# A change to a kernel

A Trainium2 kernel in Tile. Each change is traced through the code before it is run; then its result is given, and at the end why.

## The inputs

From the reference program:

~~~python
D_MODEL = 1024
BATCH = 1
SEQ = 1024
DEPTH = 1
DEC_BATCH = 8
DEC_SEQ = 8
PAST_LEN = 2048
PAGE_SIZE = 128
HEAD_DIM = 64
MIX_WIDTH = D_MODEL
GROUP_WIDTH = MIX_WIDTH // 4
RET_HEADS = GROUP_WIDTH // HEAD_DIM
RET_CHUNK = 128
ATTN_HEADS = GROUP_WIDTH // HEAD_DIM
ATTN_KV_HEADS = ATTN_HEADS // 2
ATTN_GROUP = ATTN_HEADS // ATTN_KV_HEADS
WINDOW = 128
ATTN_BLOCK = WINDOW
CONF_CH = GROUP_WIDTH
CONF_WIDTH = 31
SC_CH = GROUP_WIDTH
SC_WIDTH = 3
D_FF = 4 * D_MODEL
IN_WIDTH = 4 * GROUP_WIDTH + (ATTN_HEADS + 2 * ATTN_KV_HEADS) * HEAD_DIM + 2 * CONF_CH + 3 * SC_CH
EPS = 1e-6
kernel_name = 'hybrid_parallel_headgroup_decoder_step'
_drawn_inputs = setup_inputs
def setup_inputs(seed: int = 0) -> dict:
    key = jax.random.key(seed)
    ks = jax.random.split(key, 24)
    wb = min(WINDOW, PAST_LEN)
    def nrm(k, shape, s):
        return jax.random.normal(k, shape, jnp.float32) * s
    return {
        'x_prompt': nrm(ks[0], (BATCH, SEQ, D_MODEL), 1.0),
        'x_sample': nrm(ks[1], (DEC_BATCH, DEC_SEQ, D_MODEL), 1.0),
        'c_prompt': nrm(ks[2], (BATCH, D_MODEL), 1.0),
        'c_sample': nrm(ks[3], (DEC_BATCH, D_MODEL), 1.0),
        'state_ret': nrm(ks[4], (DEPTH, DEC_BATCH, RET_HEADS, HEAD_DIM, HEAD_DIM), 0.5),
        'cache_swa_k': nrm(ks[5], (DEPTH, DEC_BATCH, wb, ATTN_KV_HEADS, HEAD_DIM), 1.0),
        'cache_swa_v': nrm(ks[6], (DEPTH, DEC_BATCH, wb, ATTN_KV_HEADS, HEAD_DIM), 1.0),
        'state_conf': nrm(ks[7], (DEPTH, DEC_BATCH, CONF_WIDTH - 1, CONF_CH), 0.5),
        'state_sconv': nrm(ks[8], (DEPTH, DEC_BATCH, SC_WIDTH - 1, SC_CH), 1.0),
        'ada_w': nrm(ks[9], (DEPTH, D_MODEL, 6 * D_MODEL), 0.5 * D_MODEL ** -0.5),
        'ada_b': nrm(ks[10], (DEPTH, 6 * D_MODEL), 0.02),
        'norm1_g': 1.0 + nrm(ks[11], (DEPTH, D_MODEL), 0.02),
        'norm2_g': 1.0 + nrm(ks[12], (DEPTH, D_MODEL), 0.02),
        'w_in': nrm(ks[13], (DEPTH, D_MODEL, IN_WIDTH), D_MODEL ** -0.5),
        'q_norm_g': 1.0 + nrm(ks[14], (DEPTH, HEAD_DIM), 0.02),
        'k_norm_g': 1.0 + nrm(ks[15], (DEPTH, HEAD_DIM), 0.02),
        'attn_sinks': nrm(ks[16], (DEPTH, ATTN_HEADS), 0.5),
        'conf_dw': nrm(ks[17], (DEPTH, CONF_WIDTH, CONF_CH), CONF_WIDTH ** -0.5),
        'conf_ln_g': 1.0 + nrm(ks[18], (DEPTH, CONF_CH), 0.02),
        'conf_ln_b': nrm(ks[19], (DEPTH, CONF_CH), 0.02),
        'sconv_dw': nrm(ks[20], (DEPTH, SC_WIDTH, SC_CH), SC_WIDTH ** -0.5),
        'w_out': nrm(ks[21], (DEPTH, MIX_WIDTH, D_MODEL), MIX_WIDTH ** -0.5),
        'w_ff1': nrm(ks[22], (DEPTH, D_MODEL, D_FF), D_MODEL ** -0.5),
        'w_ff2': nrm(ks[23], (DEPTH, D_FF, D_MODEL), D_FF ** -0.5),
    }
def setup_inputs(seed=0):
    import zlib
    import numpy as np
    out = dict(_drawn_inputs(seed))
    spreads = {}
    factors = {'norm2_g': 6.314,
     'q_norm_g': 200.0,
     'k_norm_g': 29.382,
     'attn_sinks': 64.0,
     'conf_ln_g': 30.42,
     'conf_ln_b': 31.283,
     'state_sconv': 3.05}
    for name, (base, spread) in spreads.items():
        noise = np.random.default_rng([zlib.crc32(name.encode()), seed]).standard_normal(out[name].shape)
        drawn = base * np.exp(spread * noise) if base else spread * noise
        out[name] = jnp.asarray(drawn.astype(out[name].dtype))
    for name, factor in factors.items():
        out[name] = (out[name] * factor).astype(out[name].dtype)
    return out
~~~

## The kernel

This version passes the check below. Parts that the changes do not touch are left out, as marked.

~~~python
from contextlib import ExitStack
import numpy as np
import concourse.bass as bass
import concourse.tile as tile
from concourse import mybir
from concourse._compat import with_exitstack
F32 = mybir.dt.float32
F32R = mybir.dt.float32r
AF = mybir.ActivationFunctionType
ALU = mybir.AluOpType
AX = mybir.AxisListType
PSUM = bass.MemoryType.PSUM
P = 128
D = 1024
NT = 1088
SEQ = 1024
NB = 8
NS = 8
FF = 4096
EPS = 1e-6
CH = [(0, 384), (384, 384), (768, 320)]
PROMPT = [384, 384, 256]
G = 4
NEG = -1.0e30
MA, MB, MC, MD = 0, 2, 4, 6
IN_BLOCKS = (
# ... lines 27 to 43 left out
def mixed_rows():
    rows = list(range(256))
    for g in range(2):
        for kv in range(2):
            s = 256 + (kv * 2 + g) * 64
            rows += range(s, s + 64)
    return np.array(rows + list(range(512, 1024)))
def pack(parts):
    at, where = 0, {}
    for name, a in parts:
        where[name] = (at, a.shape[1])
        at += a.shape[1]
    out = np.zeros((P, at), np.float32)
    for name, a in parts:
        s, n = where[name]
        out[: a.shape[0], s : s + n] = a
    return out, where
def shape_constants():
# ... lines 62 to 66 left out
    def decay(n, lg):
        d = np.arange(n, dtype=f)[None, :] - np.arange(n, dtype=f)[:, None]
        return np.where(d >= 0, np.exp(np.maximum(d, 0) * lg), 0.0) * 0.125
# ... lines 70 to 75 left out
    def qdec(n, reps):
        out = np.zeros((P, 2, n * reps))
        for hh in range(2):
            for pr in range(2):
                out[hh * 64 : hh * 64 + 64, pr] = np.tile(np.exp((np.arange(n) + 1.0) * logg[2 * pr + hh]), reps)
        return out
    kdec = np.exp((P - 1.0 - np.arange(P))[:, None] * logg[None]) * 0.125
    kdec_s = np.tile(np.exp((7.0 - np.arange(8))[:, None] * logg[None]), (NB, 1)) * 0.125
# ... lines 84 to 98 left out
    bias_s = np.tile(bias_s, (4, 1))
# ... lines 100 to 109 left out
OUT_ORDER = (4, 5, 2, 3, 6, 7, 0, 1)
@with_exitstack
def decoder_step(ctx: ExitStack, tc: tile.TileContext, A, O, where):
    nc = tc.nc
    ACT, DVE, POOL = nc.scalar, nc.vector, nc.gpsimd
    class PE:
        @staticmethod
        def matmul(*args, **kw):
            return tc.keep_in_program_order(nc.tensor.matmul(*args, **kw))
        @staticmethod
        def transpose(*args, **kw):
            return tc.keep_in_program_order(nc.tensor.transpose(*args, **kw))
    cp = ctx.enter_context(tc.tile_pool(name="cp", bufs=1))
    hp = ctx.enter_context(tc.tile_pool(name="hp", bufs=2))
    wp = ctx.enter_context(tc.tile_pool(name="wp", bufs=3))
    pp = ctx.enter_context(tc.tile_pool(name="pp", bufs=1, space=PSUM))
    serial = [0]
    def nm(s):
        serial[0] += 1
        return f"{s}_{serial[0]}"
    def view(t, which, name, rows=P):
        s, n = where[which][name]
        return t[:rows, s : s + n]
    group = {"load": None, "users": []}
    after = mybir.DependencyInfo(mybir.DependencyClass.NoSync, mybir.DependencyReason.DATA)
    def table(name):
        load = ACT.preload_act_table_set(name)
        for n in group["users"]:
            tc.add_manual_dep(load.ins, n, after, reason="table")
        group["load"], group["users"] = load, []
    def act(out, in_, func, **kw):
        i = ACT.activation(out, in_, func, **kw)
        tc.add_manual_dep(i.ins, group["load"].ins.name, after, reason="table")
        group["users"].append(i.ins.name)
    cfirst = cp.tile([P, A["cfirst"].shape[1]], F32, tag="cfirst", name="cfirst")
    ACT.dma_start(cfirst, A["cfirst"])
    first = lambda n: view(cfirst, "cfirst", n)
    csq = cp.tile([P, 3 * P], F32, tag="csq", name="csq")
    ident, bd, cen = (view(csq, "csquare", n) for n in ("ident", "bd", "cen"))
    ones = cp.tile([P, P], F32, tag="ones", name="ones")
    POOL.memset(ones, 1.0 / D)
    g1, g2, ada_b = first("g1"), first("g2"), first("ada_b")
    eps = cp.tile([P, 2], F32, tag="eps", name="eps")
    DVE.memset(eps[:, 0:1], EPS)
    DVE.memset(eps[:, 1:2], EPS / 4)
    mod = cp.tile([P, 48, 9], F32, tag="mod", name="mod")
    a1 = cp.tile([P, 8, 9], F32, tag="a1", name="a1")
    a2 = cp.tile([P, 8, 9], F32, tag="a2", name="a2")
    turn = {"mm": 0, "pm": 0}
    def bank(kind, n=4):
        turn[kind] += 1
        return pp.tile([P, 512], F32, tag=f"{kind}{turn[kind] % n}", name=nm(kind))
    def mm_psum(w):
        return bank("mm")[:, :w]
    misc_banks = [4]
    def misc_psum():
        return bank("pm", misc_banks[0])
    def weight(src, lo_engine):
        raw = wp.tile([P, 1024], F32, tag="w", name=nm("w"), bufs=2)
        nc.sync.dma_start(raw, src)
        return raw, lo_engine
    def weight_split(raw, lo_engine, both=None):
        if both is None:
            hi = wp.tile([P, 1024], F32R, tag="wh", name=nm("wh"), bufs=2)
            lo = wp.tile([P, 1024], F32R, tag="wl", name=nm("wl"), bufs=2)
        else:
            hi, lo = both
        ACT.copy(hi, raw)
        lo_engine.tensor_tensor(out=lo, in0=raw, in1=hi, op=ALU.subtract)
        return hi, lo
    def product(ps, hi, lo, act, ks, w0=lambda n: n * P, span=None):
        n = len(ks)
        for x in range(*(span or (0, n))):
            ah, al = act(ks[x])
            wh, wl = hi[:, w0(x) : w0(x) + P], lo[:, w0(x) : w0(x) + P]
            PE.matmul(ps, wh, ah, start=x == 0, stop=False)
            PE.matmul(ps, wh, al, start=False, stop=False)
            PE.matmul(ps, wl, ah, start=False, stop=x == n - 1)
    def act_chunk(c):
        return [[hp.tile([P, 4, CH[c][1]], F32R, tag=f"{p}{c}", name=nm(f"{p}{c}")) for p in ("hi", "lo")]
                for half in range(2)]
    def act_tiles():
        return [act_chunk(c) for c in range(3)]
    def act_of(tiles, c):
        return lambda k: (tiles[c][k // 4][0][:, k % 4, :], tiles[c][k // 4][1][:, k % 4, :])
    def rstd(ps, w, r, t, e=0):
        ev = EPS if e == 0 else EPS / 4
        act(r, ps, AF.Ln, bias=eps[:, e : e + 1])
        act(r, r, AF.Exp, scale=-0.5)
        DVE.scalar_tensor_tensor(t, ps, ev, r, ALU.add, ALU.mult)
        DVE.scalar_tensor_tensor(t, t, -0.5, r, ALU.mult, ALU.mult)
        DVE.scalar_tensor_tensor(r, t, 1.5, r, ALU.add, ALU.mult)
    def modulated(tiles, c, k, src, r, a, b, t):
        hi, lo = tiles[c][k // 4]
        hi, lo = hi[:, k % 4, :], lo[:, k % 4, :]
        w = PROMPT[c]
        DVE.scalar_tensor_tensor(t[:, :w], src[:, :w], a[:, k, 0:1], r[:, :w], ALU.mult, ALU.mult)
        if k % 2:
            ACT.activation(t[:, :w], t[:, :w], AF.Identity, bias=b[:, k, 0:1])
            ACT.copy(hi[:, :w], t[:, :w])
            POOL.tensor_tensor(out=lo[:, :w], in0=t[:, :w], in1=hi[:, :w], op=ALU.subtract)
        else:
            ACT.activation(hi[:, :w], t[:, :w], AF.Identity, bias=b[:, k, 0:1])
            DVE.scalar_tensor_tensor(lo[:, :w], t[:, :w], b[:, k, 0:1], hi[:, :w], ALU.add, ALU.subtract)
    def modulated_sample(tiles, src, r, a, b, t):
        DVE.tensor_tensor(out=t, in0=src, in1=r.unsqueeze(1).to_broadcast([P, 8, 64]), op=ALU.mult)
        t4 = t.rearrange("p k (b q) -> p k b q", b=NB)
        for x, op in ((a, ALU.mult), (b, ALU.add)):
            DVE.tensor_tensor(out=t4, in0=t4, in1=x[:, :, 1:9].unsqueeze(3).to_broadcast([P, 8, NB, NS]), op=op)
        for half in range(2):
            hi, lo = (y[:, :, PROMPT[2] :] for y in tiles[2][half])
            th = t[:, 4 * half : 4 * half + 4, :]
            ACT.copy(hi, th)
            POOL.tensor_tensor(out=lo, in0=th, in1=hi, op=ALU.subtract)
    with ExitStack() as gctx:
        gp = gctx.enter_context(tc.tile_pool(name="gp", bufs=1))
        M = gp.tile([P, 8, NT], F32, tag="M", name="M")
        cm = gp.tile([P, A["cmix"].shape[1]], F32, tag="cmix", name="cmix")
        ca = gp.tile([P, A["cattn"].shape[1]], F32, tag="cm", name="cattn")
        def tmp(w=384):
            return gp.tile([P, 384], F32, tag="tmp", name=nm("tmp"), bufs=6)[:, :w]
        ct = first("ct").rearrange("p (k n) -> p k n", k=8)
        sc = cp.tile([P, 8, 32], F32, tag="sc", name="sc")
        POOL.memset(sc, 0.0)
        table("silu_and_others")
        act(sc[:, :, 0:9], ct, AF.Silu)
        xT = A["xT"]
        nc.sync.dma_start(M[:, :, 0:384], xT[:, :, 0:384])
        nc.sync.dma_start(csq, A["csquare"])
        loaded, ready = {}, {}
        def fetch(i):
            if i < len(IN_BLOCKS) and i not in loaded:
                loaded[i] = weight(A["w_in"][i], DVE if i < 4 else POOL)
        def wide(dtype=F32):
            return gp.tile([P, 1028], dtype, tag="sw", name=nm("sw"), bufs=3)
        def flip(dtype=F32):
            return gp.tile([P, 1024], dtype, tag="pT", name=nm("pT"))
        def prepare(i):
            if i < len(IN_BLOCKS) and i not in ready:
                fetch(i)
                both = None
                if i in (2, 3, 20, 21):
                    both = (wide(F32R)[:, 0:1024], wide(F32R)[:, 0:1024] if i in (2, 20) else flip(F32R))
                ready[i] = weight_split(*loaded[i], both)
                fetch(i + 1)
        stage_tiles = []
        def stage_load(s):
            for kp in range(4):
                t = hp.tile([P, 1024], F32, tag=f"{('hi', 'lo')[kp % 2]}{1 + s % 2}", name=nm("ada0"))
                nc.sync.dma_start(t, A["ada_0"][s, kp])
                stage_tiles.append(t)
        stage_load(0)
        fetch(0)
        fetch(1)
        stage_load(1)
        pair = cp.tile([P, 64], F32, tag="pair", name="pair")
        DVE.tensor_tensor(out=pair, in0=ident[:, 0:64], in1=ident[:, 64:P], op=ALU.add)
        def stage_sum(s, ps, kps):
            for kp in kps:
                for g in range(4):
                    PE.matmul(ps[32 * g : 32 * g + 32, 0:256], sc[:, 2 * kp + g // 2, :],
                              stage_tiles[4 * s + kp][:, g * 256 : (g + 1) * 256],
                              start=kp == 0, stop=kp == 3, tile_position=(0, 32 * g))
        def stage_copy(ps):
            flat = tmp(256)
            ACT.copy(flat, ps[:, 0:256])
            return flat
        def stage_finish(s, flat):
            pt = misc_psum()
            for t in range(2):
                PE.matmul(pt[:, t * 64 : (t + 1) * 64], flat[:, t * P : (t + 1) * P], pair, start=True, stop=True)
            src = pt[:, 0:128].rearrange("p (t g n) -> p g t n", t=2, g=2)[:, :, :, 0:9]
            k = slice(2 * s, 2 * s + 2)
            dst = mod[:, 0:16, :].rearrange("p (g k) n -> p g k n", g=2)[:, :, k, :]
            b = ada_b[:, 0:16].rearrange("p (g k) -> p g k", g=2)[:, :, k]
            DVE.tensor_tensor(out=dst, in0=src, in1=b.unsqueeze(3).to_broadcast([P, 2, 2, 9]), op=ALU.add)
            DVE.scalar_tensor_tensor(a1[:, k, :], mod[:, 8 + 2 * s : 10 + 2 * s, :], 1.0,
                                     g1[:, k].unsqueeze(2).to_broadcast([P, 2, 9]), ALU.add, ALU.mult)
        r1_all = gp.tile([P, NT], F32, tag="u0", name="r1")
        squares = {}
        def norm1_squares(c):
            c0, w = CH[c]
            for k in range(8):
                q = tmp(w)
                ACT.activation(q, M[:, k, c0 : c0 + w], AF.Square)
                if k:
                    DVE.tensor_tensor(out=squares[c], in0=squares[c], in1=q, op=ALU.add)
                else:
                    squares[c] = q
        def norm1(c):
            c0, w = CH[c]
            ps = misc_psum()[:, :w]
            PE.matmul(ps, ones, squares[c], start=True, stop=True)
            rstd(ps, w, r1_all[:, c0 : c0 + w], tmp(w))
        h = {}
        def make_h(c, ks):
            c0, w = CH[c]
            if c not in h:
                h[c] = act_chunk(c)
            r, b = r1_all[:, c0 : c0 + w], mod[:, 0:8, :]
            for k in ks:
                modulated(h, c, k, M[:, k, c0 : c0 + w], r, a1, b, tmp(w))
            if c == 2:
                xs = M[:, :, SEQ:]
                modulated_sample(h, xs, r[:, PROMPT[2] :], a1, b, xs)
        cmv = lambda n, rows=P: view(cm, "cmix", n, rows)
        jobs, background = [], []
        start_at = {}
        now = [0]
        def spawn(job):
            wait = next(job, None)
            if wait is not None:
                jobs.append([job, wait])
        def pump(n):
            for _ in range(min(n, len(background))):
                background.pop(0)()
        def tick():
            for entry in list(jobs):
                entry[1] -= 1
                if entry[1] <= 0:
                    wait = next(entry[0], None)
                    if wait is None:
                        jobs.remove(entry)
                    entry[1] = wait
            for job in start_at.pop(now[0], ()):
                spawn(job())
            pump(6)
            now[0] += 1
        def at(slot, job):
            start_at.setdefault(slot, []).append(job)
        def project(names, evac):
            idx = [IN_BLOCKS.index(n) for n in names]
            for i in idx:
                prepare(i)
            for c, (c0, w) in enumerate(CH):
                for n, i in zip(names, idx):
                    ps = mm_psum(w)
                    product(ps, *ready[i], act_of(h, c), range(8))
                    tick()
                    evac(n, c, c0, w, ps)
                    if c == 0 and len(names) == 1 and i < 19:
                        prepare(i + 1)
        ada_tiles = {}
        def ada_load(s, k):
            if s == 0:
                r = MA if k % 2 == 0 else MD
                ts = [M[:, r + half, 0:1024] for half in range(2)]
            elif k % 3 == 2:
                ts = [M[:, MA + half, 0:1024] for half in range(2)]
            else:
                ts = [wide()[:, 0:1024], wide()[:, 0:1024] if k % 3 == 0 else flip()]
            for half in range(2):
                nc.sync.dma_start(ts[half], A["ada_1"][s, k, half])
            ada_tiles[s, k] = ts
        def ada_later():
            misc_banks[0] = 3
            for s in range(2):
                ps = pp.tile([P, 512], F32, tag="pm3", name=nm("ada"))
                for k in range(8):
                    ts = ada_tiles.pop((s, k))
                    for g in range(4):
                        PE.matmul(ps[32 * g : 32 * g + 32, :], sc[:, k, :],
                                  ts[g // 2][:, (g % 2) * 512 : (g % 2 + 1) * 512], start=k == 0, stop=k == 7,
                                  tile_position=(0, 32 * g))
                    if s == 0 and k < 6:
                        ada_load(0, k + 2)
                    if s == 0 and 1 <= k < 4:
                        ada_load(1, k - 1) if k < 3 else None
                    if s == 0 and k == 6:
                        ada_load(1, 2)
                    if s == 1 and k < 5:
                        ada_load(1, k + 3)
                    yield 1
                flat = [tmp(256), tmp(256)]
                for x in range(2):
                    ACT.copy(flat[x], ps[:, x * 256 : (x + 1) * 256])
                spawn(ada_finish(s + 1, flat))
            misc_banks[0] = 4
        def ada_finish(s, flat):
            yield 1
            pt = misc_psum()
            for j in range(4):
                PE.transpose(pt[:, j * P : (j + 1) * P], flat[j // 2][:, (j % 2) * P : (j % 2 + 1) * P], ident)
            src = pt.rearrange("p (j g n) -> p g j n", j=4, g=4)[:, :, :, 0:9]
            dst = mod[:, s * 16 : (s + 1) * 16, :].rearrange("p (g j) n -> p g j n", g=4)
            b = ada_b[:, s * 16 : (s + 1) * 16].rearrange("p (g j) -> p g j", g=4)
            DVE.tensor_tensor(out=dst, in0=src, in1=b.unsqueeze(3).to_broadcast([P, 4, 4, 9]), op=ALU.add)
            if s == 2:
                DVE.scalar_tensor_tensor(a2, mod[:, 32:40, :], 1.0, g2.unsqueeze(2).to_broadcast([P, 8, 9]),
                                         ALU.add, ALU.mult)
        st_conf, st_sc = A["st_conf"], A["st_sconv"]
        glu = [gp.tile([P, 30 + SEQ + NB * 38], F32, tag=f"glu{j}", name=f"glu{j}") for j in range(2)]
        glu_s = [g[:, 30 + SEQ :].rearrange("p (b t) -> p b t", b=NB) for g in glu]
        def evac_c(n, c, c0, w, ps):
            j = int(n[2])
            sg = M[:, MC + j, c0 : c0 + w]
            if n.startswith("cb"):
                act(sg, ps, AF.Sigmoid)
            else:
                pw = PROMPT[c]
                DVE.tensor_tensor(out=glu[j][:, 30 + c0 : 30 + c0 + pw], in0=ps[:, :pw], in1=sg[:, :pw], op=ALU.mult)
                if c == 2:
                    b3 = lambda t: t[:, pw:w].rearrange("p (b q) -> p b q", b=NB)
                    DVE.tensor_tensor(out=glu_s[j][:, :, 30:38], in0=b3(ps), in1=b3(sg), op=ALU.mult)
        cdw = cmv("cdw").rearrange("p (j t) -> p j t", j=2)
        def conv_ops(j):
            spans = [(M[:, MC + j, s : s + 512], lambda t, s=s: glu[j][:, s + t : s + t + 512]) for s in (0, 512)]
            spans.append((M[:, MC + j, SEQ:].rearrange("p (b q) -> p b q", b=NB), lambda t: glu_s[j][:, :, t : t + 8]))
            for t in range(31):
                for dst, src in spans:
                    if t == 0:
                        background.append(lambda dst=dst, src=src: DVE.tensor_scalar_mul(dst, src(0), cdw[:, j, 0:1]))
                    else:
                        background.append(lambda dst=dst, src=src, t=t: DVE.scalar_tensor_tensor(
                            dst, src(t), cdw[:, j, t : t + 1], dst, ALU.mult, ALU.add))
        def conv_out():
            for j in range(2):
                nc.sync.dma_start(O["conf_p"][:, j], glu[j][:, SEQ : SEQ + 30])
                nc.sync.dma_start(O["conf_s"][:, j], glu_s[j][:, :, 8:38])
        def conf_silu(c):
            c0, w = CH[c]
            for j in range(2):
                y = M[:, MC + j, c0 : c0 + w]
                act(y, y, AF.Silu, bias=cmv("cln_b")[:, j : j + 1], scale=cmv("cln_g")[:, j : j + 1])
        def conf_norm(c):
            c0, w = CH[c]
            y = [M[:, MC + j, c0 : c0 + w] for j in range(2)]
            t = tmp(w)
            POOL.tensor_tensor(out=t, in0=y[0], in1=y[1], op=ALU.add)
            yield 1
            ps = misc_psum()[:, :w]
            PE.matmul(ps, ones, t, start=True, stop=True)
            for j in range(2):
                DVE.scalar_tensor_tensor(y[j], ps, -4.0, y[j], ALU.mult, ALU.add)
            sq = [tmp(w), tmp(w)]
            for j in range(2):
                ACT.activation(sq[j], y[j], AF.Square)
            POOL.tensor_tensor(out=sq[0], in0=sq[0], in1=sq[1], op=ALU.add)
            yield 2
            ps = misc_psum()[:, :w]
            PE.matmul(ps, ones, sq[0], start=True, stop=True)
            r = tmp(w)
            rstd(ps, w, r, sq[1], 1)
            for j in range(2):
                DVE.scalar_tensor_tensor(y[j], y[j], 0.5, r, ALU.mult, ALU.mult)
        kT = gp.tile([P, NT], F32, tag="t1", name="kT")
        kk = gp.tile([P, NB, P + 8], F32, tag="t2", name="kk")
        vc = gp.tile([P, NB, P], F32, tag="t3", name="vc")
        vT = gp.tile([P, NT], F32, tag="t4", name="vT")
        vtok = gp.tile([P, 8, P], F32, tag="t5", name="vtok")
        vnew = M[:8, MD, 0:1024].rearrange("p (b f) -> p b f", b=NB)
        def head_norm(dst, ps, w, g, then=None):
            q = tmp(w)
            ACT.activation(q, ps, AF.Square)
            yield 1
            pv = misc_psum()[:, :w]
            PE.matmul(pv, bd, q, start=True, stop=True)
            r = tmp(w)
            rstd(pv, w, r, q)
            DVE.scalar_tensor_tensor(dst, ps, g, r, ALU.mult, ALU.mult)
            if then:
                then()
        def new_keys():
            POOL.tensor_copy(kk[:, :, P:], kT[:, SEQ:].rearrange("p (b q) -> p b q", b=NB))
            nc.sync.dma_start(O["k_p"], kT[:, SEQ - P : SEQ])
            nc.sync.dma_start(O["k_s"], kk[:, :, 8:])
        def evac_ab(n, c, c0, w, ps):
            if n == "av":
                ACT.copy(vT[:, c0 : c0 + w], ps)
                spawn(values(c))
            elif n == "ak":
                spawn(head_norm(kT[:, c0 : c0 + w], ps, w, cmv("kg"), new_keys if c == 2 else None))
            else:
                spawn(head_norm(M[:, MB + int(n[2]), c0 : c0 + w], ps, w, cmv("qg")))
        def values(c):
            yield 1
            ns = range(3 * c, min(3 * c + 3, 8))
            pt = misc_psum()
            for j, n in enumerate(ns):
                PE.transpose(pt[:, j * P : (j + 1) * P], vT[:, n * P : (n + 1) * P], ident)
            n = len(ns)
            ACT.copy(vtok[:, 3 * c : 3 * c + n, :], pt[:, : n * P].rearrange("p (a b) -> p a b", a=n))
            if c < 2:
                return
            for q in range(2):
                pt = misc_psum()
                for j in range(4):
                    b = 4 * q + j
                    PE.transpose(pt[:8, j * P : (j + 1) * P], vT[:, SEQ + b * 8 : SEQ + b * 8 + 8], ident)
                ACT.copy(vnew[:, 4 * q : 4 * q + 4, :], pt[:8].rearrange("p (a b) -> p a b", a=4))
            nc.sync.dma_start(O["v_p"], vtok[:, 7, :])
            nc.sync.dma_start(O["v_s"][0 : P - 8], vc[8:P])
            nc.sync.dma_start(O["v_s"][P - 8 :], vnew)
        bias = view(ca, "cattn", "bias").rearrange("p (h k) -> p h k", h=4)
        sinks = cmv("sinks").rearrange("p (h k) -> p h k", k=1)
        def softmax(s, small, nrow):
            DVE.tensor_reduce(out=small[:, 0:nrow], in_=s, axis=AX.X, op=ALU.max)
            DVE.tensor_scalar_mul(small[:, 4 : 4 + nrow], small[:, 0:nrow], -1.0)
            for a in range(nrow):
                act(s[:, a, :], s[:, a, :], AF.Exp, bias=small[:, 4 + a : 5 + a], accum_out=small[:, 8 + a : 9 + a])
            DVE.reciprocal(small[:, 12 : 12 + nrow], small[:, 8 : 8 + nrow])
        def new_small():
            return gp.tile([P, 16], F32, tag="small", name=nm("small"), bufs=3)
        def attend(n):
            lo = 0 if n else P
            nk = 2 * P - lo
            k0 = max(n - 1, 0) * P
            small = new_small()
            s = wide().rearrange("p (h k) -> p h k", h=4)
            pss = [misc_psum().rearrange("p (g k) -> p g k", g=2) for kv in range(2)]
            for g in range(2):
                for kv in range(2):
                    PE.matmul(pss[kv][:, g, :nk], M[kv * 64 : kv * 64 + 64, MB + g, n * P : (n + 1) * P],
                              kT[kv * 64 : kv * 64 + 64, k0 : k0 + nk], start=True, stop=True)
            POOL.tensor_copy(s[:, :, 256:257], sinks)
            for kv in range(2):
                DVE.scalar_tensor_tensor(s[:, 2 * kv : 2 * kv + 2, lo:256], pss[kv][:, :, :nk], 0.125,
                                         bias[:, 2 * kv : 2 * kv + 2, lo:], ALU.mult, ALU.add)
            softmax(s[:, :, lo:], small, 4)
            p = s[:, :, lo:256]
            DVE.tensor_tensor(out=p, in0=p, in1=small[:, 12:16].unsqueeze(2).to_broadcast([P, 4, nk]), op=ALU.mult)
            yield 2
            kbs = range(2) if n else range(1, 2)
            pT = flip().rearrange("p (v b g q) -> p v b g q", v=2, b=2, g=2)
            for kv in range(2):
                pt = misc_psum().rearrange("p (b g q) -> p b g q", b=2, g=2)
                for b in kbs:
                    for g in range(2):
                        PE.transpose(pt[:, b, g, :], s[:, 2 * kv + g, b * P : (b + 1) * P], ident)
                ACT.copy(pT[:, kv, kbs[0] :], pt[:, kbs[0] :])
            yield 1
            po = misc_psum()[:, 0:256]
            for b in kbs:
                for kv in range(2):
                    PE.matmul(po[kv * 64 : kv * 64 + 64, :], vtok[:, n - 1 + b, kv * 64 : kv * 64 + 64],
                              pT[:, kv, b].rearrange("p g q -> p (g q)"), start=b == kbs[0], stop=b == 1)
            ACT.copy(M[:, MB : MB + 2, n * P : (n + 1) * P], po.rearrange("p (g q) -> p g q", g=2))
        def attend_sample():
            qz = M[:, MD + 1, 0:256].rearrange("p (b r) -> p b r", b=NB)
            POOL.memset(qz, 0.0)
            for g in range(2):
                for kv in range(2):
                    r = slice(kv * 64, kv * 64 + 64)
                    POOL.tensor_copy(qz[r, :, kv * 16 + g * 8 : kv * 16 + g * 8 + 8],
                                     M[r, MB + g, SEQ:].rearrange("p (b q) -> p b q", b=NB))
            yield 1
            ws = []
            for q in range(2):
                small = new_small()
                ws.append(wide())
                s = ws[q][:, 0:137].unsqueeze(1)
                ps = misc_psum()[:, 0:136]
                for j in range(4):
                    PE.matmul(ps[32 * j : 32 * j + 32, :], qz[:, 4 * q + j, :], kk[:, 4 * q + j, :], start=True, stop=True,
                              tile_position=(0, 32 * j))
                POOL.tensor_copy(s[:, 0, 136:137], cmv("sinks_s"))
                DVE.scalar_tensor_tensor(s[:, 0, 0:136], ps, 0.125, view(ca, "cattn", "bias_s"), ALU.mult, ALU.add)
                softmax(s, small, 1)
                DVE.tensor_scalar_mul(s[:, 0, 0:136], s[:, 0, 0:136], small[:, 12:13])
            yield 2
            for q in range(2):
                pt = misc_psum()
                PE.transpose(pt[:, 0:P], ws[q][:, 0:P], ident)
                PE.transpose(pt[:8, P : 2 * P], ws[q][:, P : P + 8], ident)
                ACT.copy(ws[q][:, 256:384], pt[:, 0:P])
                ACT.copy(ws[q][:8, 384:512], pt[:8, P : 2 * P])
            yield 1
            for q in range(2):
                pT = ws[q][:, 256:512]
                po = misc_psum()[:, 0:128].rearrange("p (b r) -> p b r", b=4)
                for j in range(4):
                    b = 4 * q + j
                    PE.matmul(po[:, j, :], vc[:, b, :], pT[:, 32 * j : 32 * j + 32], start=True, stop=False)
                    PE.matmul(po[:, j, :], vnew[:, b, :], pT[:8, P + 32 * j : P + 32 * j + 32], start=False, stop=True)
                for kv in range(2):
                    r = slice(kv * 64, kv * 64 + 64)
                    for g in range(2):
                        t0 = SEQ + 32 * q
                        DVE.tensor_copy(M[r, MB + g, t0 : t0 + 32].rearrange("p (b q) -> p b q", b=4),
                                        po[r, :, kv * 16 + g * 8 : kv * 16 + g * 8 + 8])
        ret = {"k": {}, "v": {}}
        def evac_r(n, c, c0, w, ps):
            j = int(n[2])
            if n.startswith("rq"):
                ACT.copy(M[:, MA + j, c0 : c0 + w], ps)
                return
            tiles = ret[n[1]]
            if c == 0:
                tag = {"rk0": 2, "rk1": 4, "rv0": 1, "rv1": 5}[n]
                tiles[j] = gp.tile([P, NT], F32, tag=f"t{tag}", name=n)
            ACT.copy(tiles[j][:, c0 : c0 + w], ps)
        def ret_begin():
            ret["s_in"] = gp.tile([P, NB, 2, 64], F32, tag="t3", name="s_in")
            nc.sync.dma_start(ret["s_in"], A["st_ret"])
            cr = gp.tile([P, A["cret"].shape[1]], F32, tag="cm", name="cret")
            nc.sync.dma_start(cr, A["cret"])
            crv = lambda n, rows=P: view(cr, "cret", n, rows)
            ret["rmask"] = crv("rmask").rearrange("p (h j i) -> p h j i", h=2, j=2)
            ret["smask"] = crv("smask", 64).rearrange("p (h j i) -> p h j i", h=2, j=2)
            ret["qdec"] = crv("qdec").rearrange("p (j i) -> p j i", j=2)
            ret["qdec_s"] = crv("qdec_s").rearrange("p (j i) -> p j i", j=2)
        def ret_chunk(n):
# ... lines 612 to 614 left out
            rows = slice(0, w)
            pt = misc_psum()[:w, :].rearrange("p (a j f) -> p a j f", a=2, j=2)
            for j in range(2):
                PE.transpose(pt[:, 0, j, :], k[j][:, t0 : t0 + w], ident)
                PE.transpose(pt[:, 1, j, :], v[j][:, t0 : t0 + w], ident)
            ws = wide()
            kv = ws[:, 0:512].rearrange("p (a f) -> p a f", a=2)
            kd = cmv("kdec_s" if sample else "kdec")[rows]
            DVE.tensor_tensor(out=kv[rows, 0].rearrange("p (h d) -> p h d", h=4),
# ... lines 624 to 679 left out
            else:
# ... lines 681 to 686 left out
                s = gp.tile([P, 2, 64], F32, tag="s", name=nm("s"), bufs=2)
# ... lines 688 to 699 left out
        def ret_norm(c, j):
            c0, w = CH[c]
            o = M[:, MA + j, c0 : c0 + w]
            ps = misc_psum()[:, :w]
            PE.matmul(ps, cen, o, start=True, stop=True)
            sq = tmp(w)
            ACT.activation(sq, ps, AF.Square)
            ACT.copy(o, ps)
            yield 1
            pv = misc_psum()[:, :w]
            PE.matmul(pv, bd, sq, start=True, stop=True)
            r = tmp(w)
            rstd(pv, w, r, sq)
            DVE.tensor_tensor(out=o, in0=o, in1=r, op=ALU.mult)
        sdw = cmv("sdw").rearrange("p (j t) -> p j t", j=2)
        sg = {}
        def short_begin(j):
            u = gp.tile([P, 2 + SEQ + NB * 10], F32, tag=f"u{j}", name=f"u{j}")
            us = u[:, 2 + SEQ :].rearrange("p (b t) -> p b t", b=NB)
            POOL.memset(u[:, 0:2], 0.0)
            nc.sync.dma_start(us[:, :, 0:2], st_sc[:, j])
            sg[j] = (u, us)
        def evac_s(n, c, c0, w, ps):
# ... lines 723 to 731 left out
            if c == 2:
                b3 = lambda t: t[:, pw:w].rearrange("p (b q) -> p b q", b=NB)
                DVE.tensor_tensor(out=us[:, :, 2:10], in0=b3(ps), in1=b3(y), op=ALU.mult)
                spans.append((b3(y), lambda t: us[:, :, t : t + 8]))
                nc.sync.dma_start(O["sconv_p"][:, j], u[:, SEQ : SEQ + 2])
                nc.sync.dma_start(O["sconv_s"][:, j], us[:, :, 8:10])
            for dst, src in spans:
                DVE.tensor_scalar_mul(dst, src(0), sdw[:, j, 0:1])
                for t in range(1, 3):
                    DVE.scalar_tensor_tensor(dst, src(t), sdw[:, j, t : t + 1], dst, ALU.mult, ALU.add)
        table("natural_log_exp_and_others")
        norm1_squares(0)
        norm1(0)
        quad = [mm_psum(CH[0][1]) for _ in range(4)]
        misc_banks[0] = 2
        next_two = [pp.tile([P, 512], F32, tag=f"pm{2 + x}", name=nm("pm"))[:, : CH[1][1]] for x in range(2)]
        def part(c, n, ps, *span):
            product(ps, *ready[n], act_of(h, c), range(8), span=span)
        ps = misc_psum()
        stage_sum(0, ps, range(4))
        flat = stage_copy(ps)
        prepare(0)
        prepare(1)
        stage_finish(0, flat)
        make_h(0, (0, 1))
        stage_load(2)
        ps = misc_psum()
        stage_sum(1, ps, range(1))
        for n in range(2):
            part(0, n, quad[n], 0, 2)
        stage_sum(1, ps, range(1, 4))
        flat = stage_copy(ps)
        stage_finish(1, flat)
        make_h(0, (2, 3))
        prepare(2)
        prepare(3)
        nc.sync.dma_start(M[:, :, 384:768], xT[:, :, 384:768])
        stage_load(3)
        ps = misc_psum()
        stage_sum(2, ps, range(1))
        for n in range(4):
            part(0, n, quad[n], 2 if n < 2 else 0, 4)
        stage_sum(2, ps, range(1, 4))
        flat = stage_copy(ps)
        stage_finish(2, flat)
        make_h(0, (4, 5))
        for n in range(4):
            part(0, n, quad[n], 4, 6)
        norm1_squares(1)
        norm1(1)
        make_h(1, range(6))
        ps = misc_psum()
        stage_sum(3, ps, range(4))
        flat = stage_copy(ps)
        part(1, 0, next_two[0], 0, 6)
        stage_finish(3, flat)
        make_h(0, (6, 7))
        make_h(1, (6, 7))
        part(1, 1, next_two[1], 0, 6)
        for n in range(4):
            part(0, n, quad[n], 6, 8)
        for n in range(2):
            part(1, n, next_two[n], 6, 8)
        nc.sync.dma_start(cm, A["cmix"])
        nc.sync.dma_start(M[:, :, 768:], xT[:, :, 768:])
        nc.sync.dma_start(ca, A["cattn"])
        for j in range(2):
            POOL.memset(glu[j][:, 0:30], 0.0)
            nc.sync.dma_start(glu_s[j][:, :, 0:30], st_conf[:, j])
        nc.sync.dma_start(kk[:, :, 0:P], A["cache_k"])
        nc.sync.dma_start(vc, A["cache_v"])
        names = IN_BLOCKS[:4]
        table("sigmoid_and_others")
        for n, ps in zip(names, quad):
            evac_c(n, 0, *CH[0], ps)
        for n, ps in zip(names, next_two):
            evac_c(n, 1, *CH[1], ps)
        table("natural_log_exp_and_others")
        norm1_squares(2)
        for c, i, n in [(c, i, n) for c in (1, 2) for i, n in enumerate(names)][2:]:
            if True:
                c0, w = CH[c]
                ps = mm_psum(w)
                product(ps, *ready[i], act_of(h, c), range(8))
                if c == 1 and i == 2:
                    norm1(2)
                    make_h(2, range(8))
                    table("sigmoid_and_others")
                if c == 2 and i == 0:
                    ada_load(0, 0)
                    ada_load(0, 1)
                    prepare(4)
                if c == 2:
                    now[0] = 8 + i
                    if i == 2:
                        spawn(ada_later())
                    tick()
                if c == 1 and i == 3:
                    misc_banks[0] = 4
                evac_c(n, c, c0, w, ps)
        table("natural_log_exp_and_others")
        for j in range(2):
            conv_ops(j)
        at(25, lambda: attend(0))
        at(27, lambda: attend(1))
        at(29, attend_sample)
        for n in range(2, 8):
            at(27 + 2 * n, lambda n=n: attend(n))
        for n in range(9):
            at(46 + n, lambda n=n: ret_chunk(n))
        for c in range(3):
            at(47 + c, lambda c=c: conf_norm(c))
            for j in range(2):
                at(56 + 2 * c + j - c // 2, lambda c=c, j=j: ret_norm(c, j))
        for n in ("ak", "av", "aq0", "aq1"):
            project([n], evac_ab)
        for n in ("rq0", "rq1", "rk0", "rk1"):
            project([n], evac_r)
        for n in ("sc0", "sh0"):
            if n == "sc0":
                short_begin(0)
            project([n], evac_s)
        for n in ("rv0", "rv1"):
            project([n], evac_r)
            if n == "rv0":
                ret_begin()
        short_begin(1)
# ... lines 859 to 861 left out
        gate = [gp.tile([P, NT], F32, tag=f"glu{j}", name=f"gate{j}") for j in range(2)]
        def evac_g(n, c, c0, w, ps):
            ACT.copy(gate[int(n[2])][:, c0 : c0 + w], ps)
        for n in ("rg0", "rg1"):
            project([n], evac_g)
        mix = {}
        def split_mixed(k, c, e):
            c0, w = CH[c]
            hi, lo = act_of(mix, c)(k)
            src = M[:, k, c0 : c0 + w]
            ACT.copy(hi, src)
            e.tensor_tensor(out=lo, in0=src, in1=hi, op=ALU.subtract)
# ... lines 874 to 876 left out
        for c, (c0, w) in enumerate(CH):
# ... lines 878 to 895 left out
    with ExitStack() as fctx:
        xp = fctx.enter_context(tc.tile_pool(name="xp", bufs=1))
        x1 = xp.tile([P, 8, NT], F32, tag="x1", name="x1")
        up = fctx.enter_context(tc.tile_pool(name="up", bufs=2))
        def u_tile(c, part, dtype=F32R):
            return up.tile([P, G, CH[c][1]], dtype, tag=f"u{part}{c}", name=nm(f"u{part}{c}"))
        def u_flat(c, part, dtype=F32R):
            return u_tile(c, part, dtype).rearrange("p a b -> p (a b)")
        def ut(w=384):
            return up.tile([P, 384], F32, tag="ut", name=nm("ut"), bufs=4)[:, :w]
        def add_gated(dst, ps, c, gate, t):
            pw = PROMPT[c]
            DVE.scalar_tensor_tensor(dst[:, :pw], ps[:, :pw], gate[:, 0:1], dst[:, :pw], ALU.mult, ALU.add)
            if c == 2:
                b3 = lambda a: a[:, pw : pw + 64].rearrange("p (b q) -> p b q", b=NB)
                DVE.tensor_tensor(out=b3(t), in0=b3(ps), in1=gate[:, 1:9].unsqueeze(2).to_broadcast([P, NB, NS]),
                                  op=ALU.mult)
                DVE.tensor_tensor(out=dst[:, pw : pw + 64], in0=t[:, pw : pw + 64], in1=dst[:, pw : pw + 64], op=ALU.add)
        for c0, w in CH:
# ... lines 915 to 918 left out
        done = [0, 0, 0]
        def out_block(c, m, hi, lo):
            c0, w = CH[c]
            ps = mm_psum(w)
# ... lines 923 to 934 left out
        def make_h2(c):
# ... lines 936 to 944 left out
            if c == 2:
                t = u_flat(2, "hi", F32)[:, 0:512].rearrange("p (k n) -> p k n", k=8)
                modulated_sample(h2, x1[:, :, SEQ:], r[:, PROMPT[2] :], a2, b, t)
        def weight_pair(src, engine, c):
            return weight_split(*weight(src, engine), [u_flat(c, p)[:, 0:1024] for p in ("hi", "lo")])
        for m in range(4):
# ... lines 951 to 961 left out
        NG = FF // P // G
        def ff1(g):
            u = [[u_tile(c, p) for p in ("hi", "lo")] for c in range(3)]
# ... lines 965 to 1006 left out
def kernel(**inputs):
# ... lines 1008 to 1011 left out
    def fm(x, n):
        return c_(x.T.reshape(n, P, x.shape[0]).transpose(1, 0, 2))
    def blocks(w):
        k, n = w.shape
        return c_(w.reshape(k // P, P, n // P, P).transpose(2, 1, 0, 3).reshape(n // P, P, k))
# ... lines 1017 to 1024 left out
    mixc += [
        ("cdw", fm(a["conf_dw"][0], 2).reshape(P, -1)), ("sdw", fm(a["sconv_dw"][0], 2).reshape(P, -1)),
        ("cln_g", a["conf_ln_g"][0].reshape(2, P).T), ("cln_b", a["conf_ln_b"][0].reshape(2, P).T),
        ("qg", np.tile(a["q_norm_g"][0], 2)[:, None]), ("kg", np.tile(a["k_norm_g"][0], 2)[:, None]),
        ("sinks", np.tile(sk[None], (P, 1))), ("sinks_s", np.tile(np.repeat(sk, 8), 4)[:, None]),
# ... lines 1030 to 1051 left out
    A = {n: nc.dram_tensor("in_" + n, v.shape, F32, kind="ExternalInput").ap() for n, v in arrays.items()}
    O = {n: nc.dram_tensor("out_" + n, s, F32, kind="ExternalOutput").ap() for n, s in outs.items()}
# ... lines 1054 to 1069 left out
~~~

## The check

Each version is built for the chip and then run in the instruction-level simulator with its race detector on. The run must end, and the outputs must be finite and agree with the reference within bounds. A version can fail by a data race, a semaphore race, a deadlock, NaN or inf, wrong values, a read of memory that it has not written, or a refusal by the build. The simulator fills memory that was never written with NaN and refuses most reads of bytes that still belong to an earlier tile. Tile gives a tile its slot at its first write; tiles of one tag take their slots in the order in which the code first writes them, while other ready work may be reordered; a deadlock over slots is found when the kernel is built.

## Change 1, to the kernel above

~~~diff
--- before.py
+++ after.py
@@ -248,19 +248,25 @@
             if i < len(IN_BLOCKS) and i not in ready:
                 fetch(i)
                 both = None
-                if i in (2, 3, 20, 21):
+                if i == 4:
+                    both = [gp.tile([P, n], F32R, tag=f"t{t}", name=nm("ak"))[:, 0:1024] for t, n in ((4, NT), (5, 1024))]
+                elif i in (2, 3, 20, 21):
                     both = (wide(F32R)[:, 0:1024], wide(F32R)[:, 0:1024] if i in (2, 20) else flip(F32R))
                 ready[i] = weight_split(*loaded[i], both)
                 fetch(i + 1)
         stage_tiles = []
         def stage_load(s):
             for kp in range(4):
-                t = hp.tile([P, 1024], F32, tag=f"{('hi', 'lo')[kp % 2]}{1 + s % 2}", name=nm("ada0"))
+                if s % 2:
+                    t = gp.tile([P, NT if kp < 2 else 1024], F32, tag=f"t{1 + kp}", name=nm("ada0"))[:, 0:1024]
+                else:
+                    t = hp.tile([P, 1024], F32, tag=f"{('hi', 'lo')[kp % 2]}{1 + s // 2}", name=nm("ada0"))
                 nc.sync.dma_start(t, A["ada_0"][s, kp])
                 stage_tiles.append(t)
         stage_load(0)
         fetch(0)
         fetch(1)
+        nc.sync.dma_start(M[:, :, 384:768], xT[:, :, 384:768])
         stage_load(1)
         pair = cp.tile([P, 64], F32, tag="pair", name="pair")
         DVE.tensor_tensor(out=pair, in0=ident[:, 0:64], in1=ident[:, 64:P], op=ALU.add)
@@ -307,11 +313,11 @@
             if c not in h:
                 h[c] = act_chunk(c)
             r, b = r1_all[:, c0 : c0 + w], mod[:, 0:8, :]
-            for k in ks:
-                modulated(h, c, k, M[:, k, c0 : c0 + w], r, a1, b, tmp(w))
             if c == 2:
                 xs = M[:, :, SEQ:]
                 modulated_sample(h, xs, r[:, PROMPT[2] :], a1, b, xs)
+            for k in ks:
+                modulated(h, c, k, M[:, k, c0 : c0 + w], r, a1, b, tmp(w))
         cmv = lambda n, rows=P: view(cm, "cmix", n, rows)
         jobs, background = [], []
         start_at = {}
@@ -333,7 +339,7 @@
                     entry[1] = wait
             for job in start_at.pop(now[0], ()):
                 spawn(job())
-            pump(6)
+            pump(5)
             now[0] += 1
         def at(slot, job):
             start_at.setdefault(slot, []).append(job)
@@ -415,8 +421,8 @@
         def conv_ops(j):
             spans = [(M[:, MC + j, s : s + 512], lambda t, s=s: glu[j][:, s + t : s + t + 512]) for s in (0, 512)]
             spans.append((M[:, MC + j, SEQ:].rearrange("p (b q) -> p b q", b=NB), lambda t: glu_s[j][:, :, t : t + 8]))
-            for t in range(31):
-                for dst, src in spans:
+            for dst, src in spans:
+                for t in range(31):
                     if t == 0:
                         background.append(lambda dst=dst, src=src: DVE.tensor_scalar_mul(dst, src(0), cdw[:, j, 0:1]))
                     else:
@@ -452,11 +458,7 @@
             rstd(ps, w, r, sq[1], 1)
             for j in range(2):
                 DVE.scalar_tensor_tensor(y[j], y[j], 0.5, r, ALU.mult, ALU.mult)
-        kT = gp.tile([P, NT], F32, tag="t1", name="kT")
-        kk = gp.tile([P, NB, P + 8], F32, tag="t2", name="kk")
-        vc = gp.tile([P, NB, P], F32, tag="t3", name="vc")
-        vT = gp.tile([P, NT], F32, tag="t4", name="vT")
-        vtok = gp.tile([P, 8, P], F32, tag="t5", name="vtok")
+        val = {}
         vnew = M[:8, MD, 0:1024].rearrange("p (b f) -> p b f", b=NB)
         def head_norm(dst, ps, w, g, then=None):
             q = tmp(w)
@@ -475,7 +477,10 @@
             nc.sync.dma_start(O["k_s"], kk[:, :, 8:])
         def evac_ab(n, c, c0, w, ps):
             if n == "av":
-                ACT.copy(vT[:, c0 : c0 + w], ps)
+                if c == 0:
+                    val["T"] = gp.tile([P, NT], F32, tag="t4", name="vT")
+                    val["tok"] = gp.tile([P, 8, P], F32, tag="t5", name="vtok")
+                ACT.copy(val["T"][:, c0 : c0 + w], ps)
                 spawn(values(c))
             elif n == "ak":
                 spawn(head_norm(kT[:, c0 : c0 + w], ps, w, cmv("kg"), new_keys if c == 2 else None))
@@ -483,6 +488,7 @@
                 spawn(head_norm(M[:, MB + int(n[2]), c0 : c0 + w], ps, w, cmv("qg")))
         def values(c):
             yield 1
+            vT, vtok = val["T"], val["tok"]
             ns = range(3 * c, min(3 * c + 3, 8))
             pt = misc_psum()
             for j, n in enumerate(ns):
@@ -541,7 +547,7 @@
             po = misc_psum()[:, 0:256]
             for b in kbs:
                 for kv in range(2):
-                    PE.matmul(po[kv * 64 : kv * 64 + 64, :], vtok[:, n - 1 + b, kv * 64 : kv * 64 + 64],
+                    PE.matmul(po[kv * 64 : kv * 64 + 64, :], val["tok"][:, n - 1 + b, kv * 64 : kv * 64 + 64],
                               pT[:, kv, b].rearrange("p g q -> p (g q)"), start=b == kbs[0], stop=b == 1)
             ACT.copy(M[:, MB : MB + 2, n * P : (n + 1) * P], po.rearrange("p (g q) -> p g q", g=2))
         def attend_sample():
@@ -595,7 +601,7 @@
                 return
             tiles = ret[n[1]]
             if c == 0:
-                tag = {"rk0": 2, "rk1": 4, "rv0": 1, "rv1": 5}[n]
+                tag = {"rk0": 4, "rk1": 2, "rv0": 1, "rv1": 5}[n]
                 tiles[j] = gp.tile([P, NT], F32, tag=f"t{tag}", name=n)
             ACT.copy(tiles[j][:, c0 : c0 + w], ps)
         def ret_begin():
@@ -754,50 +760,59 @@
         prepare(1)
         stage_finish(0, flat)
         make_h(0, (0, 1))
+        fetch(2)
+        fetch(3)
         stage_load(2)
-        ps = misc_psum()
-        stage_sum(1, ps, range(1))
         for n in range(2):
             part(0, n, quad[n], 0, 2)
-        stage_sum(1, ps, range(1, 4))
+        norm1_squares(1)
+        norm1(1)
+        ps = misc_psum()
+        stage_sum(1, ps, range(4))
         flat = stage_copy(ps)
         stage_finish(1, flat)
         make_h(0, (2, 3))
+        make_h(1, range(4))
+        stage_load(3)
+        nc.sync.dma_start(M[:, :, 768:], xT[:, :, 768:])
+        for n in range(2):
+            part(0, n, quad[n], 2, 4)
         prepare(2)
         prepare(3)
-        nc.sync.dma_start(M[:, :, 384:768], xT[:, :, 384:768])
-        stage_load(3)
+        for n in range(2):
+            part(1, n, next_two[n], 0, 4)
+        part(0, 2, quad[2], 0, 4)
         ps = misc_psum()
-        stage_sum(2, ps, range(1))
-        for n in range(4):
-            part(0, n, quad[n], 2 if n < 2 else 0, 4)
-        stage_sum(2, ps, range(1, 4))
+        stage_sum(2, ps, range(4))
         flat = stage_copy(ps)
+        part(0, 3, quad[3], 0, 2)
         stage_finish(2, flat)
         make_h(0, (4, 5))
-        for n in range(4):
+        make_h(1, (4, 5))
+        part(0, 3, quad[3], 2, 4)
+        for n in range(3):
             part(0, n, quad[n], 4, 6)
-        norm1_squares(1)
-        norm1(1)
-        make_h(1, range(6))
         ps = misc_psum()
         stage_sum(3, ps, range(4))
         flat = stage_copy(ps)
-        part(1, 0, next_two[0], 0, 6)
+        part(0, 3, quad[3], 4, 6)
         stage_finish(3, flat)
         make_h(0, (6, 7))
         make_h(1, (6, 7))
-        part(1, 1, next_two[1], 0, 6)
+        for n in range(2):
+            part(1, n, next_two[n], 4, 6)
         for n in range(4):
             part(0, n, quad[n], 6, 8)
         for n in range(2):
             part(1, n, next_two[n], 6, 8)
         nc.sync.dma_start(cm, A["cmix"])
-        nc.sync.dma_start(M[:, :, 768:], xT[:, :, 768:])
         nc.sync.dma_start(ca, A["cattn"])
         for j in range(2):
             POOL.memset(glu[j][:, 0:30], 0.0)
             nc.sync.dma_start(glu_s[j][:, :, 0:30], st_conf[:, j])
+        kT = gp.tile([P, NT], F32, tag="t1", name="kT")
+        kk = gp.tile([P, NB, P + 8], F32, tag="t2", name="kk")
+        vc = gp.tile([P, NB, P], F32, tag="t3", name="vc")
         nc.sync.dma_start(kk[:, :, 0:P], A["cache_k"])
         nc.sync.dma_start(vc, A["cache_v"])
         names = IN_BLOCKS[:4]
@@ -808,42 +823,52 @@
             evac_c(n, 1, *CH[1], ps)
         table("natural_log_exp_and_others")
         norm1_squares(2)
-        for c, i, n in [(c, i, n) for c in (1, 2) for i, n in enumerate(names)][2:]:
-            if True:
-                c0, w = CH[c]
-                ps = mm_psum(w)
-                product(ps, *ready[i], act_of(h, c), range(8))
-                if c == 1 and i == 2:
-                    norm1(2)
-                    make_h(2, range(8))
-                    table("sigmoid_and_others")
-                if c == 2 and i == 0:
-                    ada_load(0, 0)
-                    ada_load(0, 1)
-                    prepare(4)
-                if c == 2:
-                    now[0] = 8 + i
-                    if i == 2:
-                        spawn(ada_later())
-                    tick()
-                if c == 1 and i == 3:
-                    misc_banks[0] = 4
-                evac_c(n, c, c0, w, ps)
+        def slot(c, i, evac):
+            c0, w = CH[c]
+            ps = mm_psum(w)
+            product(ps, *ready[i], act_of(h, c), range(8))
+            if i >= 4 or c == 2:
+                tick()
+            evac(IN_BLOCKS[i], c, c0, w, ps)
+        slot(1, 2, evac_c)
+        norm1(2)
+        make_h(2, range(8))
+        table("sigmoid_and_others")
+        slot(1, 3, evac_c)
+        misc_banks[0] = 4
+        conv_ops(0)
+        prepare(4)
         table("natural_log_exp_and_others")
-        for j in range(2):
-            conv_ops(j)
-        at(25, lambda: attend(0))
-        at(27, lambda: attend(1))
-        at(29, attend_sample)
+        now[0] = 8
+        for c in range(2):
+            slot(c, 4, evac_ab)
+        tick()
+        now[0] = 10
+        table("sigmoid_and_others")
+        for i in range(4):
+            if i == 0:
+                ada_load(0, 0)
+                ada_load(0, 1)
+            if i == 1:
+                spawn(ada_later())
+            slot(2, i, evac_c)
+            if i == 1:
+                prepare(5)
+        conv_ops(1)
+        table("natural_log_exp_and_others")
+        slot(2, 4, evac_ab)
+        at(26, lambda: attend(0))
+        at(28, lambda: attend(1))
+        at(30, attend_sample)
         for n in range(2, 8):
-            at(27 + 2 * n, lambda n=n: attend(n))
+            at(28 + 2 * n, lambda n=n: attend(n))
         for n in range(9):
             at(46 + n, lambda n=n: ret_chunk(n))
         for c in range(3):
             at(47 + c, lambda c=c: conf_norm(c))
             for j in range(2):
                 at(56 + 2 * c + j - c // 2, lambda c=c, j=j: ret_norm(c, j))
-        for n in ("ak", "av", "aq0", "aq1"):
+        for n in ("av", "aq0", "aq1"):
             project([n], evac_ab)
         for n in ("rq0", "rq1", "rk0", "rk1"):
             project([n], evac_r)
~~~

### Trace

1. The diff in order.
- `prepare`: block 4 splits into F32R tiles on tags t4, t5.
- `stage_load`: odd stages use t1..t4; even stages use hi/lo 1 and 2. The xT DMA for columns 384:768 is issued early.
- `make_h`: the sample part runs before the prompt part.
- `tick`: `pump(5)` instead of 6. `conv_ops`: span outermost.
- kT, kk, vc are created later; vT, vtok are created at av's c=0, through `val`.
- `evac_r`: rk0 gets t4, rk1 gets t2.
- Opening: norm1(1), stage sums and `part` spans reordered, and xT 768: issued earlier.
- Main loop: `slot`; ak's c=0,1 come before c=2 of blocks 0..3; `ada_later` spawns at i=1; the attend jobs start one slot later.

2. Stage tiles. s=0 takes hi1 twice and lo1 twice (hp has bufs=2); s=2 takes hi2 and lo2 likewise. The hi1/lo1 tiles of chunk 1 are first written by `make_h(1, range(4))`, after `stage_sum(0,...)`. hi2/lo2 follow at `make_h(2, range(8))`, after stage_sum(2). On t1..t4, s=3 waits for the matmuls of stage_sum(1), which stand before `stage_load(3)`. kk's and vc's DMAs come after stage_sum(3). Sizes: hi2 holds 4*320=1280 words against 1024; t4 is sized by its NT tiles, and t5 already carried an NT tile for rv1. Each successor comes after its predecessor's last reader.

3. `part` coverage over k. quad[0] and quad[1]: 0-2, 2-4, 4-6, 6-8. quad[2]: 0-4, 4-6, 6-8. quad[3]: 0-2, 2-4, 4-6, 6-8. next_two: 0-4, 4-6, 6-8. No gap or repeat, and `start=x == 0` comes once per bank. Are the activations ready? `make_h(1, range(4))` stands after stage_finish(1), which fills a1 for k=2,3; (4,5) follows finish 2 and (6,7) follows finish 3. norm1_squares(1) reads M 384:768, whose DMA is now early. prepare(2) and prepare(3) precede the first parts of blocks 2 and 3.

4. Misc banks there: n=2, so pm0/pm1 alternate, and next_two owns pm2/pm3. The stage ps is copied before finish takes the next bank, and norm1(1) now sits between stages 0 and 1 with nothing open. No bank is requested while its old tile has readers still to be written.

5. Raw weights have two slots. prepare(1) already fetches 2; `fetch(3)` needs raw 1 read, which prepare(1) wrote earlier. prepare(3) fetches 4 and prepare(4) fetches 5, each after a split. wh/wl: blocks 0 and 1 hold both. prepare(5) follows slot(2,1), so block 0's slot is free; prepare(6) inside av's c=0 takes block 1's, last read in slot(2,1). Block 4 lives in t4/t5 until slot(2,4); vT's first write is in av's c=0 evacuation and vtok's in `values(0)`, both later.

6. `make_h(2)`: does the in-place sample write spoil the prompt part? `modulated` cuts `src[:, :w]` with w=256, columns 768..1023, while xs starts at 1024. norm1_squares(2) reads all columns earlier. Disjoint.

7. `conv_ops(0)` is queued before c=2 is evacuated. Span 0 has ops 0..30, writes M[MC,0:512] and reads glu[0] up to column 541, all from c=0,1. Span 1 starts at op 31 and writes M[MC,512:1024], where sg for c=2 lies. Five ops go per tick: (0,4) gives 5, (1,4) 10, the extra tick 15, then i=0: 20, i=1: 25, i=2: 30, i=3: 30..34. So op 31 is emitted in slot(2,3)'s tick. The order of the four names is left out; with j=0 evacuated by i=1 or i=2, both sg and glu[0] are finished by then. `evac_c` itself needs cb before ca for each j, and "cb1, ca1, cb0, ca0" alone would break it; the printed lines give no sign of that order. conv_ops(1) is queued after slot(2,3).

8. When do the 186 ops end? Eight ticks give 40 before now=15; 146 remain, 29 ticks of 5 through now=43, the last at 44. conf_norm starts at 47. Enough time, even at the slower pump.

9. Slot numbers: now=8, 9, 10, reset to 10, i=0..3 at 10..13, (2,4) at 14, av 15-17, aq0 18-20, aq1 21-23, rq0 24-26, rq1 27-29, rk0 30-32, rk1 33-35, sc0 36-38, sh0 39-41, rv0 42-44, rv1 45-47, from (2,4) on the same clock as before.

10. Attend delays against tag reuse.
- kT (t1): attend(7) starts at 42 and reads kT in its first stage, inside `tick`, before rv0's c=0 evacuation writes t1.
- vtok (t5): attend(7) goes 42, 44, 45; stage three reads `val["tok"]` in tick 45, before rv1's evacuation.
- kk (t2): attend_sample at 30 reads kk at 31; rk1 writes t2 at 33. rk0 at 30 takes t4, whose vT was last read at 18. This is why the tags were swapped.
- vc (t3) and vnew: last read at 34; `ret_begin` is after 44, sc0 begins at 36.
- cattn (tag cm): bias last read at 42, before cret.

11. `ada_later` at i=1: k=0 at spawn, k=1 in slot(2,1), k=2 and 3 in (2,2) and (2,3), k=4 in (2,4), 5..7 in av, s=1 k=0 at 18, k=7 at 25. At k=1, `ada_load(1, 0)` asks for two "sw" slots, but `ready[2]` holds them and slot(2,2) is written later. Is this a cycle? The DMA waits for the matmuls of slot(2,2). These need ready[2], h and a free mm bank. Ahead on PE stand ada k=1 and product(2,1); k=1 uses load(0,1), issued long before. k=2 uses load(0,2), issued at spawn, and k=3 uses load(0,3), issued just before load(1,0) by the line order in the body.

12. Continuing: load(0,4) for k=4 sits behind load(1,0) and needs slot(2,2) only. load(1,1) wants ready[3]'s wide and flip, freed by slot(2,3), which waits on none of these. s=1 matmuls come later. Thus the wait always points at PE work ahead of its consumers, and fetch(6) behind it is not needed by those products. No circle.

13. M overlaps of ada. `ada_load(0,0/1)` writes MA, MD after make_h(2) is written. vnew goes into MD in tick 18, after `ada_later`'s k=7 in tick 17. MA for s=1 k=5 is read at 23, rq0 writes MA at 24. wide: attend_sample takes two at 31, attend(2) a third at 32; attend(3) at 34 comes after the sample's last stage and after attend(2)'s second, as jobs run before `start_at`. ada's last wides are read at 25; attend(0) begins at 26.

14. Activation tables and PSUM of ak: head_norm of c=0 finishes in slot(1,4)'s tick, c=1 in the bare `tick()`, both before the sigmoid table is loaded. c=2 finishes in av's first tick under the log/exp table. ps is read one slot after its product, with four mm banks. ada's pm3 bank and `misc_banks` of 3 are kept by the generator until 26. TensorE writes and ScalarE/VectorE reads of one bank must be ordered, as the Trainium skill's PSUM page states; each product is in its own tile, so tracked dependencies order them.

15. New names: val is filled before `values` resumes; kT, kk, vc are bound before slot(0,4). The F32R tiles in t4/t5 are written by ACT.copy and by the Pool subtract, SBUF to SBUF, with no PSUM operand.

16. Weighing: the riskiest new access is `ada_load(1, 0)` claiming ready[2]'s slots early, closed by slot(2,2)'s product depending on nothing behind that DMA. Next is the order of the first four block names, closed for either natural order by op 31 falling in slot(2,3). No fault is established; the forecast is a pass.

Verdict before the run: it passes the check (chance of passing: 85 in 100).

### Result

The version passed the check.

## Why change 1 passed

A near version deadlocked:

~~~text
DeadlockException: Deadlock detected!
Tile u0_2079 (needed by I-2080, InstMemset from kernel.py::725) is waiting for a slot of tag 'u0' (without tag= or offset=, a tile's tag is its name) of pool 'gp' (bufs=1); all of that tag's slots are held by r1_113.
Tile hi1_61_290 (needed by I-296, InstActivation from kernel.py::212) is waiting for a slot of tag 'hi1' of pool 'hp' (bufs=2); all of that tag's slots are held by ada0_42_206, ada0_44_210.
Tile sw_130_862 (needed by I-864, InstDMACopy from kernel.py::365) is waiting for a slot of tag 'sw' of pool 'gp' (bufs=3); all of that tag's slots are held by sw_73_333, sw_74_334, sw_75_337.
[cut]
~~~

From that version to this one:

~~~diff
--- before.py
+++ after.py
@@ -258,5 +258,8 @@
         def stage_load(s):
             for kp in range(4):
-                t = hp.tile([P, 1024], F32, tag=f"{('hi', 'lo')[kp % 2]}{1 + s % 2}", name=nm("ada0"))
+                if s % 2:
+                    t = gp.tile([P, NT if kp < 2 else 1024], F32, tag=f"t{1 + kp}", name=nm("ada0"))[:, 0:1024]
+                else:
+                    t = hp.tile([P, 1024], F32, tag=f"{('hi', 'lo')[kp % 2]}{1 + s // 2}", name=nm("ada0"))
                 nc.sync.dma_start(t, A["ada_0"][s, kp])
                 stage_tiles.append(t)
@@ -456,7 +459,4 @@
             for j in range(2):
                 DVE.scalar_tensor_tensor(y[j], y[j], 0.5, r, ALU.mult, ALU.mult)
-        kT = gp.tile([P, NT], F32, tag="t1", name="kT")
-        kk = gp.tile([P, NB, P + 8], F32, tag="t2", name="kk")
-        vc = gp.tile([P, NB, P], F32, tag="t3", name="vc")
         val = {}
         vnew = M[:8, MD, 0:1024].rearrange("p (b f) -> p b f", b=NB)
@@ -811,4 +811,7 @@
             POOL.memset(glu[j][:, 0:30], 0.0)
             nc.sync.dma_start(glu_s[j][:, :, 0:30], st_conf[:, j])
+        kT = gp.tile([P, NT], F32, tag="t1", name="kT")
+        kk = gp.tile([P, NB, P + 8], F32, tag="t2", name="kk")
+        vc = gp.tile([P, NB, P], F32, tag="t3", name="vc")
         nc.sync.dma_start(kk[:, :, 0:P], A["cache_k"])
         nc.sync.dma_start(vc, A["cache_v"])
~~~

The place most easily broken is the slot of the staged `ada_0` weights. The new opening runs `make_h(1, range(4))` and then `part(1, n, next_two[n], 0, 4)` before `stage_sum(2, ps, range(4))`. PE issue follows code order through `tc.keep_in_program_order`, so chunk 1's hi1/lo1 tiles must be writable before stage 2's weights are consumed.

The line that keeps this right is `tag=f"{('hi', 'lo')[kp % 2]}{1 + s // 2}"`. Stage 0 uses hi1/lo1, freed by `stage_sum(0, ...)`. Stage 2 uses hi2/lo2, whose next writer is `make_h(2, range(8))`, after stage 2's matmuls. Stages 1 and 3 move to t1 to t4.

The near version has `1 + s % 2`, so stage 2 takes both hi1 slots before chunk 1 needs one. Its message says so: `Tile hi1_61_290` waits for `hi1`, held by `ada0_42_206` and `ada0_44_210`, which by the count of `nm` calls in the printed opening are stage 2's kp 0 and 2. The holders wait for `stage_sum(2)`, PE holds that behind `part(1, ...)`, and `part(1, ...)` needs hi1. The u0 and sw waits are likely downstream.

The earlier passing kernel had the same `s % 2` line; there `make_h(1, range(6))` came after `stage_sum(2, ...)`. The rule comes from the code's order and the message. No program was built from the near version.

On a chip. No chip run of this version is shown, and a pass in the simulator leaves that open.

The trace in hindsight. The forecast was right. Step 2 decided it: hi1 follows `stage_sum(0,...)` and hi2 follows `stage_sum(2)`, although step 16 ranked `ada_load(1, 0)` as riskier.

Step 7 is false at "cb1, ca1, cb0, ca0" alone would break it: any order with ca0 fourth breaks it, for example cb0, cb1, ca1, ca0, since slot(2,3) calls `tick()` with op 31 before its own `evac`.

Step 7 also rested on the left-out `IN_BLOCKS` order. The pass settles that doubt in the simulator, and with it the sw wait at `ada_load(1, 0)`. The recounted clock, 186 convolution ops ending at now=44, and the attend slots hold.

To carry over. When a reordering moves a consumer ahead of another on an engine kept in program order, check for each shared tag that the slot's current holder is last read ahead of the moved work, not behind it.
